# A change to a kernel

A Trainium2 kernel in Tile. Each change is traced through the code before it is run; then its result is given, and at the end why.

## The inputs

From the reference program:

~~~python
D_MODEL = 1024
BATCH = 1
SEQ = 1024
DEPTH = 1
MIX_WIDTH = D_MODEL
N_MIXERS = 4
GROUP_WIDTH = MIX_WIDTH // N_MIXERS
ATT_HEADS = 4
ATT_VDIM = GROUP_WIDTH // ATT_HEADS
ATT_QK = ATT_VDIM // 2
Q_BLOCK = 128
CONV_WIDTH = 31
CONV_GROUPS = 4
FNET_GROUPS = 4
SGU_CHUNK = 128
SGU_GROUPS = 4
D_FF = 4 * D_MODEL
EPS = 1e-6
A_COLS = 3 * GROUP_WIDTH
B_COLS = 2 * GROUP_WIDTH
C_COLS = GROUP_WIDTH
D_COLS = 2 * GROUP_WIDTH
IN_COLS = A_COLS + B_COLS + C_COLS + D_COLS
kernel_name = "hybrid_parallel_mixer_encoder"
_first_inputs = setup_inputs
_narrow_inputs = setup_inputs
~~~

The reference program's inputs, by name, type and shape:

~~~text
x: float32 [1, 1024, 1024]
norm1_g: float32 [1, 1024]
w_in: float32 [1, 1024, 2048]
lam_q1: float32 [1, 32]
lam_k1: float32 [1, 32]
lam_q2: float32 [1, 32]
lam_k2: float32 [1, 32]
subln_g: float32 [1, 64]
conv_dw_w: float32 [1, 31, 256]
conv_dw_b: float32 [1, 256]
conv_ln_g: float32 [1, 256]
conv_ln_b: float32 [1, 256]
conv_pw_w: float32 [1, 256, 256]
conv_pw_b: float32 [1, 256]
fnet_w: float32 [1, 4, 64, 64]
fnet_b: float32 [1, 256]
sgu_ln_g: float32 [1, 256]
sgu_ln_b: float32 [1, 256]
sgu_w: float32 [1, 4, 128, 128]
sgu_b: float32 [1, 4, 128]
w_out: float32 [1, 1024, 1024]
norm2_g: float32 [1, 1024]
w_up: float32 [1, 1024, 4096]
w_down: float32 [1, 4096, 1024]
final_g: float32 [1024]
~~~

## The kernel

This version passes the check below. Parts that the changes do not touch are left out, as marked.

~~~python
import math
from contextlib import ExitStack
import numpy as np
import concourse.bass as bass
import concourse.tile as tile
from concourse import mybir
from concourse.masks import make_identity
F32 = mybir.dt.float32
F32R = mybir.dt.float32r
BF16 = mybir.dt.bfloat16
AF = mybir.ActivationFunctionType
ALU = mybir.AluOpType
AX = mybir.AxisListType
PSUM = bass.MemoryType.PSUM
DRAM = bass.MemoryType.DRAM
P = 128
S = 1024
D = 1024
NB = 8
HEADS = 4
TAPS = 31
PAD = 15
DFF = 4096
EPS = 1e-6
SCALE = 32 ** -0.5
LAM_INIT = 0.8 - 0.6 * math.exp(-0.3 * 0)
HALF = math.sqrt(0.5)
NVEC = 77
class Trunk:
    def __init__(self, ctx, tc, io, dump=None):
        self.tc, self.nc, self.io = tc, tc.nc, io
        self.dump = dump or (lambda *a: None)
        self.sb = ctx.enter_context(tc.tile_pool(name="sb", bufs=1))
        self.ps = ctx.enter_context(tc.tile_pool(name="ps", bufs=1, space=PSUM))
        self.dr = ctx.enter_context(tc.tile_pool(name="dr", bufs=1, space=DRAM))
        self.n = 0
        self.turn = 0
        self.wturn = 0
        self.shared = False
    def t(self, tag, shape, dt=F32, bufs=1):
        self.n += 1
        return self.sb.tile(shape, dt, tag=tag, name=f"{tag}_{self.n}", bufs=bufs)
    def big(self):
        self.n += 1
        return self.ps.tile([P, 1024], F32, tag="big", name=f"big_{self.n}", bufs=2)
    def sm(self, tag="tr"):
        self.n += 1
        return self.ps.tile([P, 512], F32, tag=tag, name=f"{tag}_{self.n}", bufs=2 if tag == "tr" else 1)
    def any4(self):
        self.turn = (self.turn + 1) % 4
        return self.sm(("tr", "av", "tr", "fl")[self.turn])
    def small(self, w, bufs=4):
        return self.t(f"c{w}", [P, w], F32, bufs=bufs)
    def split(self, src, hi, lo, eng=None):
        self.nc.scalar.copy(hi, src)
        (eng or self.nc.vector).tensor_tensor(lo, src, hi.bitcast(F32), op=ALU.subtract)
    def mm3(self, out, lh, ll, rh, rl, start, stop):
        mm = self.nc.tensor.matmul
        mm(out, lh, rh, start=start, stop=False)
        mm(out, lh, rl, start=False, stop=False)
        mm(out, ll, rh, start=False, stop=stop)
    def power(self, out, in_, w):
        self.nc.gpsimd.tensor_tensor(out, in_, self.mhalf[:, :w], op=ALU.pow)
    def rstd_of(self, ss, n, w=1):
        v = self.small(w)
        self.nc.vector.tensor_scalar(v, ss, 1.0 / n, EPS, op0=ALU.mult, op1=ALU.add)
        r = self.small(w)
        self.power(r, v, w)
        return r
    def wslots(self):
        if not self.shared:
            self.wturn ^= 1
        return [f"W{4 * self.wturn + x}" for x in range(4)]
    def weights(self, dram, j):
        slots = self.wslots()
        w = []
        for h in range(2):
            hi = self.t(slots[h], [P, 4, 256], F32R)
            lo = self.t(slots[2 + h], [P, 4, 256], F32R)
            st = self.t("stg", [P, 4, 256], F32, bufs=3)
            self.nc.sync.dma_start(st, dram[j, :, 4 * h:4 * h + 4, :])
            self.split(st, hi, lo, self.nc.gpsimd)
            w += [(hi[:, k, :], lo[:, k, :]) for k in range(4)]
        return w
    def constants(self):
        nc, io = self.nc, self.io
        self.ident = self.t("ident", [P, P])
# ... lines 88 to 92 left out
        self.identb = self.t("identb", [P, P], BF16)
# ... lines 94 to 97 left out
        self.diag = self.t("diag", [P, HEADS, P], BF16)
# ... lines 99 to 108 left out
        self.qst = self.dr.tile([8, 112, S], F32, name="qst", tag="qst")
        self.kst = self.dr.tile([8, 112, S], F32, name="kst", tag="kst")
        self.vst = self.dr.tile([HEADS, P, NB, P], F32, name="vst", tag="vst")
    def bias_rows(self):
        for m in range(8):
            self.nc.sync.dma_start(self.qst[m, 96:112, :], self.io["qbias"][m // 2])
            self.nc.sync.dma_start(self.kst[m, 96:112, :], self.io["kbias"])
    def lam(self):
        nc, io = self.nc, self.io
        lv = self.t("lamv", [P, 4, 32])
        nc.sync.dma_start(lv, io["lamv"].partition_broadcast(P))
        nc.vector.tensor_tensor(lv[:, 0:2, :], lv[:, 0:2, :], lv[:, 2:4, :], op=ALU.mult)
        d = self.small(2)
        nc.vector.tensor_reduce(d, lv[:, 0:2, :], axis=AX.X, op=ALU.add)
        e = self.small(2)
        nc.scalar.activation(e, d, AF.Exp)
        self.neglam = self.t("neglam", [P, 1])
        nc.vector.tensor_scalar(self.neglam, e[:, 1:2], -LAM_INIT, None, op0=ALU.add)
        nc.vector.tensor_tensor(self.neglam, self.neglam, e[:, 0:1], op=ALU.subtract)
    def norm(self, xt, xn, gain):
        nc = self.nc
        ss = self.small(1)
        nc.scalar.activation(xn, xt, AF.Square, accum_out=ss)
        r = self.rstd_of(ss, D)
        nc.vector.scalar_tensor_tensor(xn, xt, r, gain, op0=ALU.mult, op1=ALU.mult)
    def transpose_in(self, xn, tb, xh, xl):
        nc = self.nc
        ts = slice(tb * P, (tb + len(xn)) * P)
        for k in range(8):
            pt = self.any4()
            for i, x in enumerate(xn):
                nc.tensor.transpose(pt[:, i * P:(i + 1) * P], x[:, k * P:(k + 1) * P], self.ident)
            self.split(pt[:, :len(xn) * P], xh[k][:, ts], xl[k][:, ts])
    def phase_x(self):
        nc, io = self.nc, self.io
        self.xh = [self.t(f"X{k}", [P, S], F32R) for k in range(8)]
        self.xl = [self.t(f"X{8 + k}", [P, S], F32R) for k in range(8)]
        gain = self.t("gain", [P, D])
        nc.sync.dma_start(gain, io["norm1_g"].partition_broadcast(P))
        xt = [self.t(f"T{tb}", [P, D]) for tb in range(NB)]
        xn = [self.t(f"T{8 + tb}", [P, D]) for tb in range(NB)]
        for tb in range(NB):
            nc.sync.dma_start(xt[tb], io["x"][tb * P:(tb + 1) * P, :])
        for g in (0, 2, 4, 6):
            for tb in range(g, g + 2):
                self.norm(xt[tb], xn[tb], gain)
            self.transpose_in(xn[g:g + 2], g, self.xh, self.xl)
    def cols_transposed(self, w, j):
        out = self.big()
        cs = slice(j * P, j * P + P)
        for h in range(2):
            ts = slice(512 * h, 512 * h + 512)
            for k in range(8):
                self.mm3(out[:, ts], w[k][0][:, cs], w[k][1][:, cs], self.xh[k][:, ts], self.xl[k][:, ts], k == 0, k == 7)
        return out
    def cols_tokens(self, w, tb, out):
        ts = slice(tb * P, tb * P + P)
        for k in range(8):
            self.mm3(out, self.xh[k][:, ts], self.xl[k][:, ts], w[k][0], w[k][1], k == 0, k == 7)
    def mixer_d_cols(self):
        nc, io = self.nc, self.io
        gb = self.t("T15", [P, 2, 256])
        nc.sync.dma_start(gb, io["sgu_gb"].partition_broadcast(P))
        self.sguw = self.t("T16", [P, 2, 4, P], F32R)
        st = self.t("stg", [P, 4, P], F32, bufs=3)
        nc.sync.dma_start(st, io["sgu_wT"])
        self.split(st, self.sguw[:, 0], self.sguw[:, 1])
        w = self.weights(io["w_in"], 7)
        v = [self.t(f"T{5 + h}", [P, 4, 256]) for h in range(2)]
        self.vh = [self.t(f"T{9 + h}", [P, 4, 256], F32R) for h in range(2)]
        self.vl = [self.t(f"T{11 + h}", [P, 4, 256], F32R) for h in range(2)]
        for tb in range(NB):
            pt = self.any4()
            self.cols_tokens(w, tb, pt[:, :256])
            vt = v[tb // 4][:, tb % 4, :]
            nc.scalar.copy(vt, pt[:, :256])
            st6 = self.small(6)
            nc.vector.bn_stats(st6, vt)
            mv = self.small(2)
            nc.vector.bn_aggr(mv, st6)
            var = self.small(1)
            nc.vector.tensor_scalar(var, mv[:, 1:2], EPS, None, op0=ALU.add)
            r = self.small(1)
            self.power(r, var, 1)
            nc.vector.tensor_scalar(vt, vt, mv[:, 0:1], r, op0=ALU.subtract, op1=ALU.mult)
            nc.gpsimd.tensor_tensor(vt, vt, gb[:, 0, :], op=ALU.mult)
            nc.gpsimd.tensor_tensor(vt, vt, gb[:, 1, :], op=ALU.add)
            self.split(vt, self.vh[tb // 4][:, tb % 4, :], self.vl[tb // 4][:, tb % 4, :])
        w = self.weights(io["w_in"], 6)
        self.u = [self.t(f"T{7 + h}", [P, 4, 256]) for h in range(2)]
        for tb in range(NB):
            pt = self.any4()
            self.cols_tokens(w, tb, pt[:, :256])
            nc.scalar.copy(self.u[tb // 4][:, tb % 4, :], pt[:, :256])
    def mixer_d(self):
        nc = self.nc
        for g in range(4):
            pt = self.any4()
            ps = pt.rearrange("p (n c) -> p n c", n=8)
            gs = slice(64 * g, 64 * g + 64)
            for h in range(2):
                self.mm3(ps[:, 4 * h:4 * h + 4, :], self.sguw[:, 0, g, :], self.sguw[:, 1, g, :],
                         self.vh[h][:, :, gs], self.vl[h][:, :, gs], True, True)
            for h in range(2):
                ug = self.u[h][:, :, gs]
                nc.vector.scalar_tensor_tensor(ug, ps[:, 4 * h:4 * h + 4, :], self.sgu_b[g], ug,
                                               op0=ALU.add, op1=ALU.mult)
        self.yd = [[self.t(f"T{17 + 2 * c + x}", [P, S], F32R) for x in range(2)] for c in range(2)]
        for c in range(2):
            for h in range(2):
                pt = self.any4()
                for i in range(4):
                    nc.tensor.transpose(pt[:, i * P:(i + 1) * P], self.u[h][:, i, c * P:(c + 1) * P], self.ident)
                ts = slice(512 * h, 512 * h + 512)
                self.split(pt, self.yd[c][0][:, ts], self.yd[c][1][:, ts])
    def mixer_b_cols(self):
        nc, io = self.nc, self.io
        w = self.weights(io["w_in"], 4)
        sig = [self.t(f"T{13 + c}", [P, S]) for c in range(2)]
        for c in range(2):
            g = self.cols_transposed(w, c)
            nc.scalar.activation(sig[c], g, AF.Sigmoid)
        w = self.weights(io["w_in"], 3)
        self.z = []
        for c in range(2):
            z = self.t(f"T{c}", [P, S + 2 * PAD])
            nc.gpsimd.memset(z[:, 0:PAD], 0.0)
            nc.gpsimd.memset(z[:, PAD + S:], 0.0)
            a = self.cols_transposed(w, c)
            nc.vector.tensor_tensor(z[:, PAD:PAD + S], a, sig[c], op=ALU.mult)
            self.z.append(z)
    def conv(self):
        nc = self.nc
        self.acc = []
        for c in range(2):
            acc = self.t(f"T{2 + c}", [P, S])
            z = self.z[c]
            for j in range(TAPS):
                if j == 0:
                    nc.vector.tensor_scalar(acc, z[:, 0:S], self.dw_w[c][:, 0:1], self.dw_b[c],
                                            op0=ALU.mult, op1=ALU.add)
                else:
                    nc.vector.scalar_tensor_tensor(acc, z[:, j:j + S], self.dw_w[c][:, j:j + 1], acc,
                                                   op0=ALU.mult, op1=ALU.add)
            self.acc.append(acc)
    def mixer_b(self):
        nc, io = self.nc, self.io
        pw = self.t("T0", [P, 2, 2, 256], F32R)
        st = self.t("stg", [P, 2, 256], F32, bufs=3)
        nc.sync.dma_start(st, io["conv_pw_w"])
        self.split(st, pw[:, 0], pw[:, 1])
        xc = [self.t(f"T{7 + h}", [P, 4, 256]) for h in range(2)]
        sq = self.t("T1", [P, 2, 256])
        var = self.t("cvar", [P, 32])
        for q in range(4):
            pt = self.any4()
            for i in range(2):
                for c in range(2):
                    tb = 2 * q + i
                    nc.tensor.transpose(pt[:, (2 * i + c) * P:(2 * i + c + 1) * P],
                                        self.acc[c][:, tb * P:(tb + 1) * P], self.ident)
            pv = pt.rearrange("p (n c) -> p n c", c=64)
            mu = self.small(8)
            nc.vector.tensor_reduce(mu, pv, axis=AX.X, op=ALU.add)
            nc.vector.tensor_scalar(mu, mu, 1.0 / 64, None, op0=ALU.mult)
            x = xc[q // 2][:, 2 * (q % 2):2 * (q % 2) + 2, :].rearrange("p i (g c) -> p (i g) c", c=64)
            nc.vector.tensor_tensor(x, pv, mu.unsqueeze(2).broadcast_to([P, 8, 64]), op=ALU.subtract)
            s2 = sq.rearrange("p i (g c) -> p (i g) c", c=64)
            nc.scalar.activation(s2, x, AF.Square)
            nc.vector.tensor_reduce(var[:, 8 * q:8 * q + 8], s2, axis=AX.X, op=ALU.add)
        nc.vector.tensor_scalar(var, var, 1.0 / 64, EPS, op0=ALU.mult, op1=ALU.add)
        rs = self.t("crs", [P, 32])
# ... lines 281 to 285 left out
        zl = [self.t(f"T{2 + c}", [P, S], F32R) for c in range(2)]
        for c in range(2):
            for h in range(2):
                pt = self.any4()
                for i in range(4):
                    nc.tensor.transpose(pt[:, i * P:(i + 1) * P], xc[h][:, i, c * P:(c + 1) * P], self.ident)
                z2 = self.t("T1", [P, 512])
                nc.scalar.activation(z2, pt, AF.Silu, bias=self.ln_b[c], scale=self.ln_g[c])
                ts = slice(512 * h, 512 * h + 512)
                self.split(z2, zh[c][:, ts], zl[c][:, ts])
        tags = ["T4", "T5", "T6", "T9"]
        self.yb = [[self.t(tags[2 * c + x], [P, S], F32R) for x in range(2)] for c in range(2)]
        for c in range(2):
            for h in range(2):
                pt = self.any4()
                ts = slice(512 * h, 512 * h + 512)
                for k in range(2):
                    cs = slice(c * P, c * P + P)
                    self.mm3(pt, pw[:, 0, k, cs], pw[:, 1, k, cs], zh[k][:, ts], zl[k][:, ts], k == 0, k == 1)
                self.biased(pt, self.pw_b[c], self.yb[c][0][:, ts], self.yb[c][1][:, ts])
    def biased(self, src, b, hi, lo):
        self.nc.scalar.activation(hi, src, AF.Identity, bias=b)
        self.nc.vector.scalar_tensor_tensor(lo, src, b, hi.bitcast(F32), op0=ALU.add, op1=ALU.subtract)
    def qk_cols(self):
        nc, io = self.nc, self.io
        for which in range(2):
            w = self.weights(io["w_in"], which)
            dst = (self.qst, self.kst)[which]
            for j in range(2):
                ps = self.cols_transposed(w, j)
                hi = self.t(f"T{4 + 2 * j}", [P, S], F32R)
                lo = self.t(f"T{5 + 2 * j}", [P, S], F32R)
                if which == 0:
                    nc.scalar.activation(hi, ps, AF.Copy, scale=SCALE)
                    nc.vector.scalar_tensor_tensor(lo, ps, SCALE, hi.bitcast(F32), op0=ALU.mult, op1=ALU.subtract)
                    rows = (hi, hi, lo)
                else:
                    self.split(ps, hi, lo)
                    rows = (hi, lo, hi)
                for m in range(4):
                    for r in range(3):
                        nc.sync.dma_start(dst[4 * j + m, 32 * r:32 * r + 32, :], rows[r][32 * m:32 * m + 32, :].bitcast(F32))
    def v_cols(self):
        nc, io = self.nc, self.io
        w = self.weights(io["w_in"], 2)
        for q in range(4):
            pt = self.any4()
            for i in range(2):
                self.cols_tokens(w, 2 * q + i, pt[:, 256 * i:256 * i + 256])
            vv = self.t(f"T{10 + q % 2}", [P, HEADS, 2, P], F32R)
            for i in range(2):
                src = pt[:, 256 * i:256 * i + 256].rearrange("p (h c) -> p h c", h=HEADS)
                self.split(src, vv[:, :, i, 0:64], vv[:, :, i, 64:128])
            nc.sync.dma_start(self.vst[:, :, 2 * q:2 * q + 2, :].rearrange("h p t x -> p h t x"), vv.bitcast(F32))
    def mixer_c_cols(self):
        io = self.io
        w = self.weights(io["w_in"], 5)
        tags = ["T4", "T5", "T6", "T9"]
        self.ct = [[self.t(tags[2 * c + x], [P, S], F32R) for x in range(2)] for c in range(2)]
        for c in range(2):
            ps = self.cols_transposed(w, c)
            self.split(ps, self.ct[c][0], self.ct[c][1])
    def mixer_c(self):
        nc, io = self.nc, self.io
        fc = self.t("T14", [P, 2, P], F32R)
        nc.gpsimd.dma_start(fc, io["dft_ch"])
        x1 = [self.t(f"T{10 + h}", [P, 4, 256]) for h in range(2)]
        for q in range(4):
            pt = self.any4()
            for i in range(2):
                tb = 2 * q + i
                ts = slice(tb * P, tb * P + P)
                for c in range(2):
                    self.mm3(pt[:, 256 * i + c * P:256 * i + (c + 1) * P], self.ct[c][0][:, ts], self.ct[c][1][:, ts],
                             fc[:, 0, :], fc[:, 1, :], True, True)
            nc.scalar.copy(x1[q // 2][:, 2 * (q % 2):2 * (q % 2) + 2, :], pt.rearrange("p (i c) -> p i c", i=2))
        tt = nc.vector.tensor_tensor
        sa = self.t("T12", [P, 4, 256])
# ... lines 364 to 401 left out
        for x in range(2):
            nc.vector.tensor_scalar(fwn[0:62, x, :], fw[0:62, 1, x, :].bitcast(F32), -1.0, None, op0=ALU.mult)
        ah = self.t("T7", [66, 2, 514], F32R)
        al = self.t("T8", [66, 2, 514], F32R)
# ... lines 406 to 409 left out
        for pr in range(2):
            for which in range(2):
                n0, n = ((0, 66), (66, 62))[which]
                cs = slice(pr * P + n0, pr * P + n0 + n)
                pt = self.any4()
                pv = pt.rearrange("p (r k) -> p r k", r=8)[0:n]
                tc_, ts_ = tabs[2 * which], tabs[2 * which + 1]
                def stat(ref):
                    i, j = ref
                    return csh[i][:, j, cs], csl[i][:, j, cs]
                for r in (0, 4):
                    self.mm3(pv[:, r, :], *stat(cosr[r]), tc_[:, 0, r, :], tc_[:, 1, r, :], True, True)
                for r in (1, 2, 3):
                    rr = slice(r, 9 - r, 8 - 2 * r)
                    self.mm3(pv[:, rr, :], *stat(cosr[r]), tc_[:, 0, rr, :], tc_[:, 1, rr, :], True, False)
                    self.mm3(pv[:, rr, :], *stat(sinr[r]), ts_[:, 0, rr, :], ts_[:, 1, rr, :], False, True)
                hi, lo = ((ah, al), (bh, bl))[which]
                src = pv.rearrange("p r k -> p k r")
                self.split(src, hi[:, pr, 0:512].rearrange("p (k r) -> p k r", r=8),
                           lo[:, pr, 0:512].rearrange("p (k r) -> p k r", r=8))
                if which == 0:
                    pn = self.any4()
                    lh, ll = stat(cosr[0])
                    nc.tensor.matmul(pn[0:n, 0:2], lh, nyq, start=True, stop=False)
                    nc.tensor.matmul(pn[0:n, 0:2], ll, nyq, start=False, stop=True)
                    self.split(pn[0:n, 0:2], hi[:, pr, 512:514], lo[:, pr, 512:514])
        tags = ["T15", "T16", "T10", "T11"]
        self.yc = [[self.t(tags[2 * c + x], [P, S], F32R) for x in range(2)] for c in range(2)]
        for pr in range(2):
            ws = slice(pr * P, pr * P + P)
            for half in range(2):
                ks = slice(half, half + 512)
                pt = self.any4()
                self.mm3(pt, fw[0:66, 0, 0, ws], fw[0:66, 0, 1, ws], ah[:, pr, ks], al[:, pr, ks], True, False)
                m = fw[:, 1] if half == 0 else fwn
                self.mm3(pt, m[0:62, 0, ws], m[0:62, 1, ws], bh[:, pr, ks], bl[:, pr, ks], False, True)
                if half == 0:
                    os = slice(0, 512)
                else:
                    os = slice(1023, 511, -1)
                self.biased(pt, self.fn_b[pr], self.yc[pr][0][:, os], self.yc[pr][1][:, os])
    def head(self, h, after=None):
        nc = self.nc
        ks = []
        for m in range(2):
            kt = self.t(f"X{2 * (h % 2) + m}", [112, S], F32R)
            nc.sync.dma_start(kt.bitcast(F32), self.kst[2 * h + m])
            ks.append(kt)
        v = self.t(f"X{4 + h % 2}", [P, NB, P], F32R)
        nc.sync.dma_start(v.bitcast(F32), self.vst[h])
        for half in range(2):
            qt = self.t(("X6", "X7")[half], [112, 2, 512], F32R)
            nc.sync.dma_start(qt.bitcast(F32), self.qst[2 * h:2 * h + 2, :, 512 * half:512 * half + 512].rearrange("m r t -> r m t"))
            for pr in range(2):
                self.attend(h, ks, v, qt, 2 * half + pr)
                if after:
                    after(2 * half + pr)
    def attend(self, h, ks, v, qt, pr):
        nc, ya = self.nc, self.ya
        sums = self.small(4)
        w = []
        for i in range(2):
            qb = 2 * pr + i
            ps_ = []
            for m in range(2):
                sc = self.big()
                q = qt[:, m, (qb % 4) * P:(qb % 4 + 1) * P]
                for kh in range(2):
                    own = qb - 4 * kh
                    if not 0 <= own < 4:
                        parts = [(0, 4)]
                    else:
                        parts = [x for x in ((0, own), (own, own + 1), (own + 1, 4)) if x[0] < x[1]]
                    for x, y in parts:
                        cs = slice(512 * kh + P * x, 512 * kh + P * y)
                        dg = x == own and y == own + 1
                        nc.tensor.matmul(sc[:, cs], q, ks[m][:, cs], start=True, stop=not dg)
                        if dg:
                            nc.tensor.matmul(sc[:, cs], self.identb, self.diag[:, h, :], start=False, stop=True)
                nm = self.small(1)
                nc.vector.tensor_reduce(nm, sc, axis=AX.X, op=ALU.max, negate=True)
                p = self.t(f"X{8 + qb % 4}" if m == 0 else f"W{4 + qb % 4}", [P, S])
                nc.scalar.activation(p, sc, AF.Exp, bias=nm, accum_out=sums[:, 2 * m + i:2 * m + i + 1])
                ps_.append(p)
            w.append(ps_)
        rec = self.small(4)
        nc.vector.reciprocal(rec, sums)
        cc = self.small(2)
        nc.vector.scalar_tensor_tensor(cc, sums[:, 0:2], self.neglam, rec[:, 2:4], op0=ALU.mult, op1=ALU.mult)
        for i in range(2):
            p1, p2 = w[i]
            if i == 0:
                nc.vector.scalar_tensor_tensor(p1, p2, cc[:, i:i + 1], p1, op0=ALU.mult, op1=ALU.add)
            else:
                nc.gpsimd.tensor_scalar(p2, p2, cc[:, i:i + 1], 0.0, op0=ALU.mult, op1=ALU.add)
                nc.gpsimd.tensor_tensor(p1, p1, p2, op=ALU.add)
        av = self.sm("av")
        for kp in range(4):
            pt = self.sm()
            pv = pt.rearrange("p (k q) -> p k q", k=2)
            for kk in range(2):
                for i in range(2):
                    kb = 2 * kp + kk
                    nc.tensor.transpose(pv[:, kk, i * P:(i + 1) * P], w[i][0][:, kb * P:(kb + 1) * P], self.ident)
            wt = self.t(("X12", "X13")[kp % 2], [P, 2, 2, 256], F32R)
            self.split(pv, wt[:, 0], wt[:, 1])
            for kk in range(2):
                kb = 2 * kp + kk
                if kb > 0:
                    nc.tensor.matmul(av[0:64, 0:256], v[:, kb, 0:64], wt[:, 1, kk, :], start=False, stop=False)
                nc.tensor.matmul(av[:, 0:256], v[:, kb, :], wt[:, 0, kk, :], start=kb == 0, stop=kb == 7)
                if kb == 0:
                    nc.tensor.matmul(av[0:64, 0:256], v[:, kb, 0:64], wt[:, 1, kk, :], start=False, stop=False)
        avs = self.t("avs", [P, 256], F32, bufs=2)
        nc.scalar.copy(avs, av[:, 0:256])
        po = self.sm()
        for i in range(2):
            nc.tensor.matmul(po[:, 64 * i:64 * i + 64], avs[:, i * P:(i + 1) * P], self.fold, start=True, stop=True)
        ss = self.small(2)
        oo = self.t("oo", [P, P], F32, bufs=2)
        nc.scalar.copy(oo, po[:, 0:P])
        junk = self.t("junk", [P, P], F32)
        for i in range(2):
            nc.scalar.activation(junk[:, 64 * i:64 * i + 64], oo[:, 64 * i:64 * i + 64], AF.Square,
                                 scale=rec[:, i:i + 1], accum_out=ss[:, i:i + 1])
        r = self.rstd_of(ss, 64, 2)
        for i in range(2):
            qb = 2 * pr + i
            nc.vector.tensor_scalar(ya[qb // 4][:, qb % 4, 64 * h:64 * h + 64], oo[:, 64 * i:64 * i + 64],
                                    rec[:, i:i + 1], r[:, i:i + 1], op0=ALU.mult, op1=ALU.mult)
    def attended(self, pr):
        nc, ya = self.nc, self.ya
        pt = self.any4()
        pv = pt.rearrange("p (c q) -> p c q", c=2)
        for c in range(2):
            for i in range(2):
                qb = 2 * pr + i
                nc.tensor.transpose(pv[:, c, i * P:(i + 1) * P], ya[qb // 4][:, qb % 4, c * P:(c + 1) * P], self.ident)
        yt = self.t("stg", [P, 2, 2, 256], F32R, bufs=3)
        nc.scalar.activation(yt[:, 0], pv, AF.Copy, scale=self.subln_s)
        nc.vector.scalar_tensor_tensor(yt[:, 1], pv, self.subln_s, yt[:, 0].bitcast(F32), op0=ALU.mult, op1=ALU.subtract)
        return yt
    def w_out_bcd(self):
        nc, io = self.nc, self.io
        tags = ["T0", "T1", "T2", "T3", "T7", "T8", "T12", "T13"]
        self.x2 = [self.t(tags[tb], [P, D]) for tb in range(NB)]
        for tb in range(NB):
            nc.sync.dma_start(self.x2[tb], io["x"][tb * P:(tb + 1) * P, :])
        ys = self.yb + self.yc + self.yd
        for j in range(4):
            w = self.weights(io["w_out"], j)
            for tb in range(NB):
                ts = slice(tb * P, tb * P + P)
                pt = self.sm("fl")
                for k in range(6):
                    self.mm3(pt[:, :256], ys[k][0][:, ts], ys[k][1][:, ts], w[2 + k][0], w[2 + k][1], k == 0, k == 5)
                xs = self.x2[tb][:, 256 * j:256 * j + 256]
                nc.vector.tensor_tensor(xs, pt[:, :256], xs, op=ALU.add)
    def w_out_a_weights(self):
        nc, io = self.nc, self.io
        slots = self.wslots()
        self.wa = []
        for k in range(2):
            hi = self.t(slots[k], [P, D], F32R)
            lo = self.t(slots[2 + k], [P, D], F32R)
            st = self.t("stg", [P, D], F32, bufs=3)
            nc.sync.dma_start(st.rearrange("p (j c) -> p j c", j=4), io["w_out"][:, :, k, :].rearrange("j p c -> p j c"))
            self.split(st, hi, lo, nc.gpsimd)
            self.wa.append((hi, lo))
        self.gain = self.t("gain", [P, D])
        nc.sync.dma_start(self.gain, io["norm2_g"].partition_broadcast(P))
        tags = ["T4", "T5", "T6", "T9", "T10", "T11", "T15", "T16", "T17", "T18", "T19", "T20", "T14", "X0", "X1", "X4"]
        self.xh = [self.t(tags[k], [P, S], F32R) for k in range(8)]
        self.xl = [self.t(tags[8 + k], [P, S], F32R) for k in range(8)]
    def w_out_a(self, pr):
        nc = self.nc
        wa = self.wa
        yt = self.attended(pr)
        xn = []
        for i in range(2):
            tb = 2 * pr + i
            ts = slice(i * P, i * P + P)
            for j in range(2):
                pt = self.any4()
                cs = slice(512 * j, 512 * j + 512)
                for k in range(2):
                    self.mm3(pt, yt[:, 0, k, ts], yt[:, 1, k, ts], wa[k][0][:, cs], wa[k][1][:, cs], k == 0, k == 1)
                nc.vector.tensor_tensor(self.x2[tb][:, cs], pt, self.x2[tb][:, cs], op=ALU.add)
            xn.append(self.t("stg", [P, D], F32, bufs=3))
            self.norm(self.x2[tb], xn[i], self.gain)
        self.transpose_in(xn, 2 * pr, self.xh, self.xl)
    def mlp(self):
        nc, io = self.nc, self.io
        for f2 in range(DFF // 256):
            gs, ds = [], []
            for i in range(2):
                f = 2 * f2 + i
                wu = [self.t(f"W{2 * i + x}", [P, 8, P], F32R) for x in range(2)]
                st = self.t("stg", [P, 8, P], F32, bufs=3)
                nc.sync.dma_start(st, io["w_up"][f])
                self.split(st, wu[0], wu[1])
                up = self.big()
                for h in range(2):
                    ts = slice(512 * h, 512 * h + 512)
                    for k in range(8):
                        self.mm3(up[:, ts], wu[0][:, k, :], wu[1][:, k, :], self.xh[k][:, ts], self.xl[k][:, ts], k == 0, k == 7)
                r = self.t(f"X{12 + f % 2}", [P, S])
                nc.scalar.activation(r, up, AF.Relu)
                nc.vector.tensor_tensor(r, r, r, op=ALU.mult)
                gh = self.t(f"X{6 + f % 3}", [P, S], F32R)
                gl = self.t(f"X{9 + f % 3}", [P, S], F32R)
                self.split(r, gh, gl)
                gs.append((gh, gl))
                wd = [self.t(f"W{4 + 2 * i + x}", [P, D], F32R) for x in range(2)]
                st = self.t("stg", [P, D], F32, bufs=3)
                nc.sync.dma_start(st, io["w_down"][f])
                self.split(st, wd[0], wd[1])
                ds.append(wd)
            for tb in range(NB):
                ts = slice(tb * P, tb * P + P)
                for j in range(2):
                    cs = slice(512 * j, 512 * j + 512)
                    pt = self.any4()
                    for i in range(2):
                        self.mm3(pt, gs[i][0][:, ts], gs[i][1][:, ts], ds[i][0][:, cs], ds[i][1][:, cs], i == 0, i == 1)
                    nc.vector.tensor_tensor(self.x2[tb][:, cs], pt, self.x2[tb][:, cs], op=ALU.add)
    def final(self):
        nc, io = self.nc, self.io
        gain = self.t("gain", [P, D])
        nc.sync.dma_start(gain, io["final_g"].partition_broadcast(P))
        for tb in range(NB):
            o = self.t(f"X{2 + tb % 2}", [P, D])
            ss = self.small(1)
            nc.scalar.activation(o, self.x2[tb], AF.Square, accum_out=ss)
            r = self.rstd_of(ss, D)
            nc.vector.scalar_tensor_tensor(o, self.x2[tb], r, gain, op0=ALU.mult, op1=ALU.mult)
            nc.sync.dma_start(io["out"][tb * P:(tb + 1) * P, :], o)
    def run(self):
        self.constants()
        self.phase_x()
        self.mixer_d_cols()
        self.mixer_b_cols()
        self.mixer_d()
        self.bias_rows()
        self.qk_cols()
        self.lam()
        self.mixer_c_cols()
        self.v_cols()
        self.mixer_c()
        self.conv()
        self.mixer_b()
        self.subln_s = self.t("sublns", [P, 1])
        self.nc.vector.tensor_scalar(self.subln_s, self.subln, 1.0 - LAM_INIT, None, op0=ALU.mult)
        self.shared, self.wturn = True, 0
        self.ya = [self.t(f"X{14 + i}", [P, 4, 256]) for i in range(2)]
        for h in range(HEADS - 1):
            self.head(h)
        self.w_out_bcd()
        self.w_out_a_weights()
        self.head(HEADS - 1, self.w_out_a)
        self.mlp()
        self.final()
def _f32r(a):
    b = np.ascontiguousarray(a, np.float32).view(np.uint32).astype(np.uint64)
    b = (b + 0x7FF + ((b >> 12) & 1)) & 0xFFFFF000
    return b.astype(np.uint32).view(np.float32)
def _pair(a):
    hi = _f32r(a.astype(np.float32))
    lo = _f32r((a - hi.astype(np.float64)).astype(np.float32))
    return hi, lo
def _constants():
    c = {}
# ... lines 682 to 706 left out
def _layouts(a):
# ... lines 708 to 724 left out
    sub = np.tile(f("subln_g")[0], 2)[:, None]
# ... lines 726 to 729 left out
    for pr in range(2):
# ... lines 731 to 739 left out
def kernel(**inputs):
    import concourse.bacc as bacc
    from concourse.bass_utils import run_bass_kernel_spmd
    nc = bacc.Bacc("TRN2", target_bir_lowering=False, num_devices=1)
    arrays, io = {}, {}
    for name, a in {**_layouts(inputs), **_constants()}.items():
        a = np.ascontiguousarray(a)
        arrays[f"in_{name}_dram"] = a
        io[name] = nc.dram_tensor(f"in_{name}_dram", a.shape, mybir.dt.from_np(a.dtype), kind="ExternalInput").ap()
    io["out"] = nc.dram_tensor("out_0_dram", (S, D), F32, kind="ExternalOutput").ap()
    with tile.TileContext(nc) as tc, ExitStack() as ctx:
        Trunk(ctx, tc, io).run()
    r = run_bass_kernel_spmd(nc, [arrays], core_ids=[0])
    return r.results[0]["out_0_dram"].reshape(1, S, D)
~~~

## The check

Each version is built for the chip and then run in the instruction-level simulator with its race detector on. The run must end, and the outputs must be finite and agree with the reference within bounds. A version can fail by a data race, a semaphore race, a deadlock, NaN or inf, wrong values, a read of memory that it has not written, or a refusal by the build. The simulator fills memory that was never written with NaN and refuses most reads of bytes that still belong to an earlier tile. Tile gives a tile its slot at its first write; tiles of one tag take their slots in the order in which the code first writes them, while other ready work may be reordered; a deadlock over slots is found when the kernel is built.

## Change 1, to the kernel above

~~~diff
--- before.py
+++ after.py
@@ -48,8 +48,8 @@
         return self.ps.tile([P, 512], F32, tag=tag, name=f"{tag}_{self.n}", bufs=2 if tag == "tr" else 1)
     def any4(self):
         self.turn = (self.turn + 1) % 4
-        return self.sm(("tr", "av", "tr", "fl")[self.turn])
-    def small(self, w, bufs=4):
+        return self.sm(("tr", "fl" if self.shared else "av", "tr", "fl")[self.turn])
+    def small(self, w, bufs=8):
         return self.t(f"c{w}", [P, w], F32, bufs=bufs)
     def split(self, src, hi, lo, eng=None):
         self.nc.scalar.copy(hi, src)
@@ -153,6 +153,11 @@
             for tb in range(g, g + 2):
                 self.norm(xt[tb], xn[tb], gain)
             self.transpose_in(xn[g:g + 2], g, self.xh, self.xl)
+    def columns(self):
+        w = self.ahead
+        if self.groups:
+            self.ahead = self.weights(self.io["w_in"], self.groups.pop(0))
+        return w
     def cols_transposed(self, w, j):
         out = self.big()
         cs = slice(j * P, j * P + P)
@@ -173,12 +178,12 @@
         st = self.t("stg", [P, 4, P], F32, bufs=3)
         nc.sync.dma_start(st, io["sgu_wT"])
         self.split(st, self.sguw[:, 0], self.sguw[:, 1])
-        w = self.weights(io["w_in"], 7)
+        w = self.columns()
         v = [self.t(f"T{5 + h}", [P, 4, 256]) for h in range(2)]
         self.vh = [self.t(f"T{9 + h}", [P, 4, 256], F32R) for h in range(2)]
         self.vl = [self.t(f"T{11 + h}", [P, 4, 256], F32R) for h in range(2)]
         for tb in range(NB):
-            pt = self.any4()
+            pt = self.sm()
             self.cols_tokens(w, tb, pt[:, :256])
             vt = v[tb // 4][:, tb % 4, :]
             nc.scalar.copy(vt, pt[:, :256])
@@ -194,16 +199,16 @@
             nc.gpsimd.tensor_tensor(vt, vt, gb[:, 0, :], op=ALU.mult)
             nc.gpsimd.tensor_tensor(vt, vt, gb[:, 1, :], op=ALU.add)
             self.split(vt, self.vh[tb // 4][:, tb % 4, :], self.vl[tb // 4][:, tb % 4, :])
-        w = self.weights(io["w_in"], 6)
+        w = self.columns()
         self.u = [self.t(f"T{7 + h}", [P, 4, 256]) for h in range(2)]
         for tb in range(NB):
-            pt = self.any4()
+            pt = self.sm()
             self.cols_tokens(w, tb, pt[:, :256])
             nc.scalar.copy(self.u[tb // 4][:, tb % 4, :], pt[:, :256])
     def mixer_d(self):
         nc = self.nc
         for g in range(4):
-            pt = self.any4()
+            pt = self.sm("av")
             ps = pt.rearrange("p (n c) -> p n c", n=8)
             gs = slice(64 * g, 64 * g + 64)
             for h in range(2):
@@ -216,19 +221,19 @@
         self.yd = [[self.t(f"T{17 + 2 * c + x}", [P, S], F32R) for x in range(2)] for c in range(2)]
         for c in range(2):
             for h in range(2):
-                pt = self.any4()
+                pt = self.sm("av")
                 for i in range(4):
                     nc.tensor.transpose(pt[:, i * P:(i + 1) * P], self.u[h][:, i, c * P:(c + 1) * P], self.ident)
                 ts = slice(512 * h, 512 * h + 512)
                 self.split(pt, self.yd[c][0][:, ts], self.yd[c][1][:, ts])
     def mixer_b_cols(self):
         nc, io = self.nc, self.io
-        w = self.weights(io["w_in"], 4)
+        w = self.columns()
         sig = [self.t(f"T{13 + c}", [P, S]) for c in range(2)]
         for c in range(2):
             g = self.cols_transposed(w, c)
             nc.scalar.activation(sig[c], g, AF.Sigmoid)
-        w = self.weights(io["w_in"], 3)
+        w = self.columns()
         self.z = []
         for c in range(2):
             z = self.t(f"T{c}", [P, S + 2 * PAD])
@@ -261,7 +266,7 @@
         sq = self.t("T1", [P, 2, 256])
         var = self.t("cvar", [P, 32])
         for q in range(4):
-            pt = self.any4()
+            pt = self.sm("fl")
             for i in range(2):
                 for c in range(2):
                     tb = 2 * q + i
@@ -286,7 +291,7 @@
         zl = [self.t(f"T{2 + c}", [P, S], F32R) for c in range(2)]
         for c in range(2):
             for h in range(2):
-                pt = self.any4()
+                pt = self.sm("fl")
                 for i in range(4):
                     nc.tensor.transpose(pt[:, i * P:(i + 1) * P], xc[h][:, i, c * P:(c + 1) * P], self.ident)
                 z2 = self.t("T1", [P, 512])
@@ -297,7 +302,7 @@
         self.yb = [[self.t(tags[2 * c + x], [P, S], F32R) for x in range(2)] for c in range(2)]
         for c in range(2):
             for h in range(2):
-                pt = self.any4()
+                pt = self.sm("fl")
                 ts = slice(512 * h, 512 * h + 512)
                 for k in range(2):
                     cs = slice(c * P, c * P + P)
@@ -309,12 +314,12 @@
     def qk_cols(self):
         nc, io = self.nc, self.io
         for which in range(2):
-            w = self.weights(io["w_in"], which)
+            w = self.columns()
             dst = (self.qst, self.kst)[which]
             for j in range(2):
                 ps = self.cols_transposed(w, j)
-                hi = self.t(f"T{4 + 2 * j}", [P, S], F32R)
-                lo = self.t(f"T{5 + 2 * j}", [P, S], F32R)
+                hi = self.t("stg", [P, S], F32R, bufs=3)
+                lo = self.t("stg", [P, S], F32R, bufs=3)
                 if which == 0:
                     nc.scalar.activation(hi, ps, AF.Copy, scale=SCALE)
                     nc.vector.scalar_tensor_tensor(lo, ps, SCALE, hi.bitcast(F32), op0=ALU.mult, op1=ALU.subtract)
@@ -327,19 +332,17 @@
                         nc.sync.dma_start(dst[4 * j + m, 32 * r:32 * r + 32, :], rows[r][32 * m:32 * m + 32, :].bitcast(F32))
     def v_cols(self):
         nc, io = self.nc, self.io
-        w = self.weights(io["w_in"], 2)
-        for q in range(4):
-            pt = self.any4()
-            for i in range(2):
-                self.cols_tokens(w, 2 * q + i, pt[:, 256 * i:256 * i + 256])
-            vv = self.t(f"T{10 + q % 2}", [P, HEADS, 2, P], F32R)
-            for i in range(2):
-                src = pt[:, 256 * i:256 * i + 256].rearrange("p (h c) -> p h c", h=HEADS)
-                self.split(src, vv[:, :, i, 0:64], vv[:, :, i, 64:128])
-            nc.sync.dma_start(self.vst[:, :, 2 * q:2 * q + 2, :].rearrange("h p t x -> p h t x"), vv.bitcast(F32))
+        w = self.columns()
+        for tb in range(NB):
+            pt = self.sm()
+            self.cols_tokens(w, tb, pt[:, 0:256])
+            vv = self.t("avs", [P, HEADS, P], F32R, bufs=2)
+            src = pt[:, 0:256].rearrange("p (h c) -> p h c", h=HEADS)
+            self.split(src, vv[:, :, 0:64], vv[:, :, 64:128])
+            nc.sync.dma_start(self.vst[:, :, tb, :].rearrange("h p x -> p h x"), vv.bitcast(F32))
     def mixer_c_cols(self):
         io = self.io
-        w = self.weights(io["w_in"], 5)
+        w = self.columns()
         tags = ["T4", "T5", "T6", "T9"]
         self.ct = [[self.t(tags[2 * c + x], [P, S], F32R) for x in range(2)] for c in range(2)]
         for c in range(2):
@@ -351,7 +354,7 @@
         nc.gpsimd.dma_start(fc, io["dft_ch"])
         x1 = [self.t(f"T{10 + h}", [P, 4, 256]) for h in range(2)]
         for q in range(4):
-            pt = self.any4()
+            pt = self.sm("fl")
             for i in range(2):
                 tb = 2 * q + i
                 ts = slice(tb * P, tb * P + P)
@@ -411,7 +414,7 @@
             for which in range(2):
                 n0, n = ((0, 66), (66, 62))[which]
                 cs = slice(pr * P + n0, pr * P + n0 + n)
-                pt = self.any4()
+                pt = self.sm("fl")
                 pv = pt.rearrange("p (r k) -> p r k", r=8)[0:n]
                 tc_, ts_ = tabs[2 * which], tabs[2 * which + 1]
                 def stat(ref):
@@ -428,7 +431,7 @@
                 self.split(src, hi[:, pr, 0:512].rearrange("p (k r) -> p k r", r=8),
                            lo[:, pr, 0:512].rearrange("p (k r) -> p k r", r=8))
                 if which == 0:
-                    pn = self.any4()
+                    pn = self.sm("fl")
                     lh, ll = stat(cosr[0])
                     nc.tensor.matmul(pn[0:n, 0:2], lh, nyq, start=True, stop=False)
                     nc.tensor.matmul(pn[0:n, 0:2], ll, nyq, start=False, stop=True)
@@ -439,7 +442,7 @@
             ws = slice(pr * P, pr * P + P)
             for half in range(2):
                 ks = slice(half, half + 512)
-                pt = self.any4()
+                pt = self.sm("fl")
                 self.mm3(pt, fw[0:66, 0, 0, ws], fw[0:66, 0, 1, ws], ah[:, pr, ks], al[:, pr, ks], True, False)
                 m = fw[:, 1] if half == 0 else fwn
                 self.mm3(pt, m[0:62, 0, ws], m[0:62, 1, ws], bh[:, pr, ks], bl[:, pr, ks], False, True)
@@ -448,80 +451,93 @@
                 else:
                     os = slice(1023, 511, -1)
                 self.biased(pt, self.fn_b[pr], self.yc[pr][0][:, os], self.yc[pr][1][:, os])
-    def head(self, h, after=None):
-        nc = self.nc
-        ks = []
+    def load_head(self, h):
+        nc = self.nc
+        self.ks = []
         for m in range(2):
             kt = self.t(f"X{2 * (h % 2) + m}", [112, S], F32R)
             nc.sync.dma_start(kt.bitcast(F32), self.kst[2 * h + m])
-            ks.append(kt)
-        v = self.t(f"X{4 + h % 2}", [P, NB, P], F32R)
-        nc.sync.dma_start(v.bitcast(F32), self.vst[h])
-        for half in range(2):
-            qt = self.t(("X6", "X7")[half], [112, 2, 512], F32R)
-            nc.sync.dma_start(qt.bitcast(F32), self.qst[2 * h:2 * h + 2, :, 512 * half:512 * half + 512].rearrange("m r t -> r m t"))
-            for pr in range(2):
-                self.attend(h, ks, v, qt, 2 * half + pr)
-                if after:
-                    after(2 * half + pr)
-    def attend(self, h, ks, v, qt, pr):
-        nc, ya = self.nc, self.ya
-        sums = self.small(4)
-        w = []
-        for i in range(2):
-            qb = 2 * pr + i
-            ps_ = []
-            for m in range(2):
-                sc = self.big()
-                q = qt[:, m, (qb % 4) * P:(qb % 4 + 1) * P]
-                for kh in range(2):
-                    own = qb - 4 * kh
-                    if not 0 <= own < 4:
-                        parts = [(0, 4)]
-                    else:
-                        parts = [x for x in ((0, own), (own, own + 1), (own + 1, 4)) if x[0] < x[1]]
-                    for x, y in parts:
-                        cs = slice(512 * kh + P * x, 512 * kh + P * y)
-                        dg = x == own and y == own + 1
-                        nc.tensor.matmul(sc[:, cs], q, ks[m][:, cs], start=True, stop=not dg)
-                        if dg:
-                            nc.tensor.matmul(sc[:, cs], self.identb, self.diag[:, h, :], start=False, stop=True)
-                nm = self.small(1)
-                nc.vector.tensor_reduce(nm, sc, axis=AX.X, op=ALU.max, negate=True)
-                p = self.t(f"X{8 + qb % 4}" if m == 0 else f"W{4 + qb % 4}", [P, S])
-                nc.scalar.activation(p, sc, AF.Exp, bias=nm, accum_out=sums[:, 2 * m + i:2 * m + i + 1])
-                ps_.append(p)
-            w.append(ps_)
-        rec = self.small(4)
+            self.ks.append(kt)
+        self.v = self.t(f"X{4 + h % 2}", [P, NB, P], F32R)
+        nc.sync.dma_start(self.v.bitcast(F32), self.vst[h])
+    def load_q(self, h, half):
+        self.qt = self.t(("X6", "X7")[half], [112, 2, 512], F32R)
+        self.nc.sync.dma_start(self.qt.bitcast(F32), self.qst[2 * h:2 * h + 2, :, 512 * half:512 * half + 512].rearrange("m r t -> r m t"))
+    def scores(self, n, step):
+        nc = self.nc
+        h, pr = divmod(n, 4)
+        i, m = divmod(step, 2)
+        if step == 0:
+            if pr == 0:
+                self.load_head(h)
+            if pr % 2 == 0:
+                self.load_q(h, pr // 2)
+            self.st[n] = dict(h=h, pr=pr, v=self.v, sums=self.small(4), w=[[None, None], [None, None]])
+        st = self.st[n]
+        qb = 2 * pr + i
+        sc = self.big()
+        q = self.qt[:, m, (qb % 4) * P:(qb % 4 + 1) * P]
+        for kh in range(2):
+            own = qb - 4 * kh
+            if not 0 <= own < 4:
+                parts = [(0, 4)]
+            else:
+                parts = [x for x in ((0, own), (own, own + 1), (own + 1, 4)) if x[0] < x[1]]
+            for x, y in parts:
+                cs = slice(512 * kh + P * x, 512 * kh + P * y)
+                dg = x == own and y == own + 1
+                nc.tensor.matmul(sc[:, cs], q, self.ks[m][:, cs], start=True, stop=not dg)
+                if dg:
+                    nc.tensor.matmul(sc[:, cs], self.identb, self.diag[:, h, :], start=False, stop=True)
+        nm = self.small(1)
+        nc.vector.tensor_reduce(nm, sc, axis=AX.X, op=ALU.max, negate=True)
+        p = self.t(f"X{8 + qb % 4}" if m == 0 else f"W{4 + qb % 4}", [P, S])
+        nc.scalar.activation(p, sc, AF.Exp, bias=nm, accum_out=st["sums"][:, 2 * m + i:2 * m + i + 1])
+        st["w"][i][m] = p
+    def combine(self, n):
+        nc = self.nc
+        st = self.st[n]
+        sums = st["sums"]
+        rec = st["rec"] = self.small(4)
         nc.vector.reciprocal(rec, sums)
         cc = self.small(2)
         nc.vector.scalar_tensor_tensor(cc, sums[:, 0:2], self.neglam, rec[:, 2:4], op0=ALU.mult, op1=ALU.mult)
         for i in range(2):
-            p1, p2 = w[i]
+            p1, p2 = st["w"][i]
             if i == 0:
                 nc.vector.scalar_tensor_tensor(p1, p2, cc[:, i:i + 1], p1, op0=ALU.mult, op1=ALU.add)
             else:
                 nc.gpsimd.tensor_scalar(p2, p2, cc[:, i:i + 1], 0.0, op0=ALU.mult, op1=ALU.add)
                 nc.gpsimd.tensor_tensor(p1, p1, p2, op=ALU.add)
-        av = self.sm("av")
-        for kp in range(4):
-            pt = self.sm()
-            pv = pt.rearrange("p (k q) -> p k q", k=2)
-            for kk in range(2):
-                for i in range(2):
-                    kb = 2 * kp + kk
-                    nc.tensor.transpose(pv[:, kk, i * P:(i + 1) * P], w[i][0][:, kb * P:(kb + 1) * P], self.ident)
-            wt = self.t(("X12", "X13")[kp % 2], [P, 2, 2, 256], F32R)
-            self.split(pv, wt[:, 0], wt[:, 1])
+    def apply(self, n, kp):
+        nc = self.nc
+        st = self.st[n]
+        if kp == 0:
+            st["av"] = self.sm("av")
+        av, v = st["av"], st["v"]
+        pt = self.sm()
+        pv = pt.rearrange("p (k q) -> p k q", k=2)
+        for i in range(2):
             for kk in range(2):
                 kb = 2 * kp + kk
-                if kb > 0:
-                    nc.tensor.matmul(av[0:64, 0:256], v[:, kb, 0:64], wt[:, 1, kk, :], start=False, stop=False)
-                nc.tensor.matmul(av[:, 0:256], v[:, kb, :], wt[:, 0, kk, :], start=kb == 0, stop=kb == 7)
-                if kb == 0:
-                    nc.tensor.matmul(av[0:64, 0:256], v[:, kb, 0:64], wt[:, 1, kk, :], start=False, stop=False)
-        avs = self.t("avs", [P, 256], F32, bufs=2)
-        nc.scalar.copy(avs, av[:, 0:256])
+                nc.tensor.transpose(pv[:, kk, i * P:(i + 1) * P], st["w"][i][0][:, kb * P:(kb + 1) * P], self.ident)
+        wt = self.t(("X12", "X13")[kp % 2], [P, 2, 2, 256], F32R)
+        self.split(pv, wt[:, 0], wt[:, 1])
+        for kk in range(2):
+            kb = 2 * kp + kk
+            if kb > 0:
+                nc.tensor.matmul(av[0:64, 0:256], v[:, kb, 0:64], wt[:, 1, kk, :], start=False, stop=False)
+            nc.tensor.matmul(av[:, 0:256], v[:, kb, :], wt[:, 0, kk, :], start=kb == 0, stop=kb == 7)
+            if kb == 0:
+                nc.tensor.matmul(av[0:64, 0:256], v[:, kb, 0:64], wt[:, 1, kk, :], start=False, stop=False)
+        if kp == 3:
+            st["avs"] = self.t("avs", [P, 256], F32, bufs=2)
+            nc.scalar.copy(st["avs"], av[:, 0:256])
+    def heads_out(self, n):
+        nc = self.nc
+        st = self.st.pop(n)
+        h, pr, rec = st["h"], st["pr"], st["rec"]
+        avs = st["avs"]
         po = self.sm()
         for i in range(2):
             nc.tensor.matmul(po[:, 64 * i:64 * i + 64], avs[:, i * P:(i + 1) * P], self.fold, start=True, stop=True)
@@ -535,8 +551,29 @@
         r = self.rstd_of(ss, 64, 2)
         for i in range(2):
             qb = 2 * pr + i
-            nc.vector.tensor_scalar(ya[qb // 4][:, qb % 4, 64 * h:64 * h + 64], oo[:, 64 * i:64 * i + 64],
+            nc.vector.tensor_scalar(self.ya[qb // 4][:, qb % 4, 64 * h:64 * h + 64], oo[:, 64 * i:64 * i + 64],
                                     rec[:, i:i + 1], r[:, i:i + 1], op0=ALU.mult, op1=ALU.mult)
+    def attention(self):
+        self.st = {}
+        N = 4 * HEADS
+        for step in range(4):
+            self.scores(0, step)
+        for n in range(N):
+            self.combine(n)
+            for kp in range(4):
+                self.apply(n, kp)
+                if n + 1 < N:
+                    self.scores(n + 1, kp)
+                if kp == 1 and n > 0:
+                    self.heads_out(n - 1)
+            if n >= 14:
+                self.w_out_a(n - 14)
+            if n == 11:
+                self.w_out_bcd()
+                self.w_out_a_weights()
+        self.heads_out(N - 1)
+        for pr in (2, 3):
+            self.w_out_a(pr)
     def attended(self, pr):
         nc, ya = self.nc, self.ya
         pt = self.any4()
@@ -646,27 +683,26 @@
             nc.sync.dma_start(io["out"][tb * P:(tb + 1) * P, :], o)
     def run(self):
         self.constants()
+        self.groups = [7, 6, 4, 3, 5, 0, 1, 2]
+        self.ahead = self.weights(self.io["w_in"], self.groups.pop(0))
         self.phase_x()
         self.mixer_d_cols()
         self.mixer_b_cols()
+        self.mixer_c_cols()
         self.mixer_d()
         self.bias_rows()
+        self.mixer_c()
         self.qk_cols()
         self.lam()
-        self.mixer_c_cols()
         self.v_cols()
-        self.mixer_c()
         self.conv()
         self.mixer_b()
         self.subln_s = self.t("sublns", [P, 1])
         self.nc.vector.tensor_scalar(self.subln_s, self.subln, 1.0 - LAM_INIT, None, op0=ALU.mult)
         self.shared, self.wturn = True, 0
         self.ya = [self.t(f"X{14 + i}", [P, 4, 256]) for i in range(2)]
-        for h in range(HEADS - 1):
-            self.head(h)
-        self.w_out_bcd()
-        self.w_out_a_weights()
-        self.head(HEADS - 1, self.w_out_a)
+        self.attention()
+        self.shared = False
         self.mlp()
         self.final()
 def _f32r(a):
@@ -747,7 +783,7 @@
         arrays[f"in_{name}_dram"] = a
         io[name] = nc.dram_tensor(f"in_{name}_dram", a.shape, mybir.dt.from_np(a.dtype), kind="ExternalInput").ap()
     io["out"] = nc.dram_tensor("out_0_dram", (S, D), F32, kind="ExternalOutput").ap()
-    with tile.TileContext(nc) as tc, ExitStack() as ctx:
+    with tile.TileContext(nc, schedule_with_timeline_sim=True) as tc, ExitStack() as ctx:
         Trunk(ctx, tc, io).run()
     r = run_bass_kernel_spmd(nc, [arrays], core_ids=[0])
     return r.results[0]["out_0_dram"].reshape(1, S, D)
~~~

### Trace

1. The diff in order.
   - `any4`: the "av" turn becomes "fl" once `shared` is set. `small`: 4 to 8 slots.
   - `columns`: new; hands over weights loaded one group ahead (W0-W7, "stg").
   - PSUM tags: `mixer_d_cols` and `v_cols` use "tr", `mixer_d` uses "av", `mixer_b` and `mixer_c` use "fl".
   - `qk_cols`: hi/lo move from T4-T7 to "stg". `v_cols`: one block per trip, in "avs" instead of T10/T11.
   - Attention: split into `load_head`, `load_q`, `scores`, `combine`, `apply`, `heads_out`, `attention`.
   - `run`: `mixer_c_cols` moves before `mixer_d`, `mixer_c` before `qk_cols`; `shared` is False for `mlp`. The context gains `schedule_with_timeline_sim=True`.

2. Weight groups. `groups = [7, 6, 4, 3, 5, 0, 1, 2]`. Calls of `columns`: d takes 7, 6; b takes 4, 3; c takes 5; qk takes 0, 1; v takes 2. Each index matches the one it replaces. `wturn ^= 1` gives 7 in W4-W7, 6 in W0-W3, 4 in W4-W7, 3 in W0-W3, 5 in W4-W7, 0 in W0-W3, 1 in W4-W7, 2 in W0-W3. When group 4 is loaded into W4-W7, the readers of group 7 are already coded. The last call finds `groups` empty and only returns. Correct columns reach every user.

3. "stg" has 3 slots of 4096 bytes; hi and lo of `[P, S]` in four-byte elements fit. In `qk_cols`, which=0, the order is two stages for group 1, hi, lo, hi, lo, then two stages for group 2. Could group 2's stage hold a slot that group 0's drain needs? Its split waits for the matmuls of group 0, whose drains use hi/lo tiles coded earlier in "stg". Every wait points backwards.

4. `mixer_c_cols` now precedes `mixer_d`. It writes `tags = ["T4", "T5", "T6", "T9"]`. T4 held xt[4], T5 and T6 held `v`, all finished by then. T9 holds `self.vh[0]`, which `mixer_d` reads through `self.vh[h][:, :, gs]`, coded later. Is `ct[1][1]` written over live data, or does it wait for ever? A tile's release depends on all its accessors, so the first write of `ct[1][1]` (a Vector subtract) waits for the `mixer_d` matmuls.

5. Does anything in `mixer_d` wait on that subtract? It needs sguw (T16), vh, vl (T9-T12), u (T7, T8), PSUM "av", and T17-T20 for yd. The earlier "av" tiles come from `phase_x` only; T17-T20 have no printed earlier holder. No "big", no "stg", no W slot is used. `mixer_c_cols` holds two "big" buffers, which `mixer_d` does not request. So `mixer_d` is ready work that may go ahead, and the subtract follows. The graph has no cycle, though straight code order would not be a legal schedule here; the placement depends on the reordering that Tile allows. The "av" tag shares no slot with what the blocked write holds.

6. `mixer_c` before `qk_cols`. Printed slots: fc in T14 (after sig[1]), x1 in T10/T11 (after vh[1], vl[0], read by the earlier `mixer_d`), sa in T12, ah/al in T7/T8 (after u). yc takes T15, T16, T10, T11; `v_cols` no longer wants T10/T11. Lines 364 to 401 and 406 to 409 are left out, so tags of the tables cannot be checked against the still-live X and W tiles. In "fl", `pt` is split before `pn` is written, and `pn` is split before the next `pt`; one slot serves.

7. `v_cols`. `vv` is `[P, 4, 128]`; `src` is `[P, 4, 64]`, split into 0:64 and 64:128. `self.vst[:, :, tb, :]` is (h, p, x), rearranged to p, h, x: shapes agree, and tb 0..7 fills all 8 blocks that `self.vst[h]` loads. Two-slot "avs" frees at each store.

8. Attention slots by hand. n=0: p tiles X8, X9 and W4, W5. `scores(1, kp)` writes X10, X11, W6, W7 while `apply(0, kp)` reads X8, X9. n=1: `scores(2)` returns to X8, X9; `apply(0, 3)` is coded before. At n=15 no scores follow. w_out weights use W0-W3 since `wturn` is 0 and `shared` holds it there; no clash with W4-W7.

9. Does `scores(n+1)` replace state that n still needs? `self.ks` and `self.qt` are read only by scores, and all four steps of n precede step 0 of n+1. `v` is kept in `st[n]`. At n=3, `load_head(1)` takes X2, X3, X5, while `apply(3)` reads X4. At n=7, `load_head(2)` takes X4 again after head 0's applies ended at n=3. The half index `pr // 2` selects X6 or X7, and `qb % 4` matches that half.

10. Small tiles. c4 order: sums0, rec0, sums1, rec1. rec0 is last read in `heads_out(0)` during n=1, by when sums2 is the newest: five live at most, eight slots. `st["rec"]` is set by `combine(n)` before `heads_out(n)`; `st["avs"]` by `apply(n, 3)`. "avs" has two slots, and avs(n) is read during n+1 before avs(n+1) is written.

11. PSUM. big 2 x 2 banks, tr 2, av 1, fl 1: eight, unchanged. One "av" lives from `apply(n, 0)` to the copy at kp=3. `any4` with `shared` set never asks for "av". In an accumulation the first `av` matmul starts at kb=0 over all 128 rows and 256 columns; the interleaved scores go to "big" banks. The Trainium skill's PSUM page says a starting matmul clears the bits only within its own bank and quadrants, so the open sum survives.

12. Is ya complete for each `w_out_a`? n=14: pr 0 needs n=12, output at n=13. n=15: pr 1 needs n=13, output at n=14. After the loop `heads_out(15)` precedes pr 2 and 3; `heads_out(14)` came at n=15. `w_out_bcd` and `w_out_a_weights` run at n=11, so x2 and `wa` exist. xl tiles X0, X1, X4 belonged to head 2, finished at `apply(11, 3)`; head 3 holds X2, X3, X5.

13. Space. avs grows 2 x 1024 bytes; five small tags grow four slots each, 640 bytes if padded to 32. Printed tags: X 65536, W 32768, T about 86208, stg 12288, gain 4096, avs 4096, diag 1024, oo 1024, the rest about 4 KiB with the smalls. That is near 211100 of about 212992 bytes; the SBUF page of the Trainium skill gives roughly 208 KiB usable. It fits on the printed lines, but constants are partly left out.

14. Operands: GpSimd touches only SBUF (p1, p2, weight splits). hi/lo in "stg" and "avs" are written by ScalarE and VectorE from PSUM, legal. `mlp` runs with `shared` False, where "av" is free again and W0-W7 are named directly.

15. Weighing: no wrong index, missing write or cyclic wait was found in printed lines. The riskiest new access is `ct[1][1]` in T9 against `vh[0]`; it is closed by `mixer_d`, which needs nothing that the blocked write holds. Remaining risk is a build-time slot deadlock there or in the unseen `mixer_c` tags, then space. The forecast is a pass.

Verdict before the run: it passes the check (chance of passing: 75 in 100).

### Result

The version passed the check.

## Why change 1 passed

A near version deadlocked:

~~~text
DeadlockException: Deadlock detected!
Tile gain_1602_9512 (needed by I-9513, InstDMACopy from kernel.py::671) is waiting for a slot of tag 'gain' of pool 'sb' (bufs=1); all of that tag's slots are held by gain_803_4460.
Tile big_911_4821 (needed by I-4822, InstMatmult from kernel.py::486) is waiting for a slot of tag 'big' of pool 'ps' (bufs=2); all of that tag's slots are held by big_896_4766, big_902_4790.
Tile av_875_4674 (needed by I-4675, InstMatmult from kernel.py::59) is waiting for a slot of tag 'av' of pool 'ps' (bufs=1); all of that tag's slots are held by av_853_4597.
[cut]
~~~

From that version to this one (the hunks that bear on the fault; 17 others are left out):

~~~diff
--- before.py
+++ after.py
@@ -49,6 +49,6 @@
     def any4(self):
         self.turn = (self.turn + 1) % 4
-        return self.sm(("tr", "av", "tr", "fl")[self.turn])
-    def small(self, w, bufs=4):
+        return self.sm(("tr", "fl" if self.shared else "av", "tr", "fl")[self.turn])
+    def small(self, w, bufs=8):
         return self.t(f"c{w}", [P, w], F32, bufs=bufs)
     def split(self, src, hi, lo, eng=None):
@@ -551,6 +554,4 @@
             nc.vector.tensor_scalar(self.ya[qb // 4][:, qb % 4, 64 * h:64 * h + 64], oo[:, 64 * i:64 * i + 64],
                                     rec[:, i:i + 1], r[:, i:i + 1], op0=ALU.mult, op1=ALU.mult)
-        if h == HEADS - 1:
-            self.w_out_a(pr)
     def attention(self):
         self.st = {}
@@ -566,8 +567,12 @@
                 if kp == 1 and n > 0:
                     self.heads_out(n - 1)
+            if n >= 14:
+                self.w_out_a(n - 14)
             if n == 11:
                 self.w_out_bcd()
                 self.w_out_a_weights()
         self.heads_out(N - 1)
+        for pr in (2, 3):
+            self.w_out_a(pr)
     def attended(self, pr):
         nc, ya = self.nc, self.ya
~~~

The place most likely to break is `w_out_a`, which now runs beside an attention whose single "av" slot is open from `apply(n, 0)` to the copy at `kp == 3`. Two changes keep it right: with `shared` set, `any4` asks for "fl" instead of "av", and `w_out_a(n - 14)` comes after `apply(n, 3)`, not inside `heads_out`.

The near version called `w_out_a(pr)` from `heads_out(n - 1)` at `kp == 1`. Counting the `self.n` suffixes from gain_803, av_853 is the accumulator of n=13 and av_875 is a product tile of `w_out_a(0)`, matching its `mm3` instruction at kernel.py::59. That tile waits for av_853, which needs `apply(13, 2)` and `apply(13, 3)`. Their "tr" tiles are first written after those of `transpose_in`, which need the norm of `x2[0]`, hence av_875: a cycle. big_896 and big_902 are the scores of n=14, steps 2 and 3. They are likely held because their `nm` tiles are queued in `c1` behind that norm's tiles. The final gain is likely a consequence.

The rule is first-write order within a tag, stated with the check; the message shows the holders. Which of the two changes alone would suffice is not run.

On a chip. No chip run of this version is shown, and a pass in the simulator leaves that open.

The trace in hindsight. The forecast was right. Step 11 noted one of the two changes with "never asks for "av"", and step 12 checked the new placement for ready data; but step 15 named `ct[1][1]` as riskiest, and no step saw that an "av" request by `w_out_a` inside an open "av", whose later "tr" tiles are queued behind those of `w_out_a`, would lock.

False numbers: step 10, "five live at most": at `heads_out(0)` only rec0, rec1 and sums2 are live, three, so four c4 slots would do. Step 13, "about 86208": on the printed lines T0 and T1 take 4216 bytes, T7 and T8 4112, the other 17 take 4096, in all 86288 before padding; the left-out lines may widen a tag.

The pass settles the slot order of steps 4 and 5, and the space of step 13. Steps 6 and 13 rested partly on left-out lines.

To carry over. When work that draws on rotating PSUM tags is moved inside a software-pipelined loop, check whether it asks for a one-slot tag whose open tile needs later-coded tiles queued behind that same work.
